# A change to a kernel

A Trainium2 kernel in raw Bass. Each change is traced through the code before it is run; then its result is given, and at the end why.

## The inputs

From the reference program:

~~~python
D_MODEL = 1024
BATCH = 1
SEQ = 1024
DEPTH = 1
DEC_BATCH = 8
DEC_SEQ = 16
PAST_LEN = 1024
CHUNK = 64
GMLP_CHUNK = 128
GMLP_WIDTH = D_MODEL // 2
GMLP_HEADS = 4
GMLP_HEAD_DIM = GMLP_WIDTH // GMLP_HEADS
SSM_WIDTH = D_MODEL - GMLP_WIDTH
SSM_GROUP = 16
SSM_GROUPS = SSM_WIDTH // SSM_GROUP
SSM_STATE = 64
MIX_WIDTH = GMLP_WIDTH + SSM_WIDTH
IN_WIDTH = 2 * GMLP_WIDTH + SSM_WIDTH
N_EXPERTS = 16
N_EXPERT_GROUPS = 4
EXPERTS_PER_GROUP = N_EXPERTS // N_EXPERT_GROUPS
TOP_K = 2
D_EXPERT = D_MODEL // 2
EPS = 1e-6
DT_MIN = 1e-3
DT_MAX = 1e-1
kernel_name = 'hybrid_gmlp_s5_moe_stream_step'
F32 = jnp.float32
~~~

The reference program's inputs, by name, type and shape:

~~~text
x_prompt: float32 [1, 1024, 1024]
x_sample: float32 [8, 16, 1024]
c_prompt: float32 [1, 1024]
c_sample: float32 [8, 1024]
state_s5_re: float32 [1, 8, 32, 64]
state_s5_im: float32 [1, 8, 32, 64]
w_ada: float32 [1, 1024, 6144]
b_ada: float32 [1, 6144]
g_norm_mix: float32 [1, 1024]
g_norm_ffn: float32 [1, 1024]
w_in: float32 [1, 1024, 1536]
gmlp_v_gain: float32 [1, 512]
gmlp_w_spatial: float32 [1, 4, 128, 128]
gmlp_b_spatial: float32 [1, 4, 128]
s5_a_re: float32 [1, 32, 64]
s5_a_im: float32 [1, 32, 64]
s5_log_dt: float32 [1, 32]
s5_b_re: float32 [1, 32, 64, 16]
s5_b_im: float32 [1, 32, 64, 16]
s5_c_re: float32 [1, 32, 16, 64]
s5_c_im: float32 [1, 32, 16, 64]
s5_d: float32 [1, 32, 16]
s5_w_glu: float32 [1, 512, 512]
s5_b_glu: float32 [1, 512]
w_out: float32 [1, 1024, 1024]
w_router: float32 [1024, 16]
b_router: float32 [16]
w_gate: float32 [1, 16, 1024, 512]
w_up: float32 [1, 16, 1024, 512]
w_down: float32 [1, 16, 512, 1024]
g_final: float32 [1024]
~~~

## The kernel

This version passes the check below. Parts that the changes do not touch are left out, as marked.

~~~python
import math
from contextlib import ExitStack
import concourse.bass as bass
from concourse import mybir
ALU = mybir.AluOpType
ACT = mybir.ActivationFunctionType
AX = mybir.AxisListType
F32 = mybir.dt.float32
I32 = mybir.dt.int32
BF16 = mybir.dt.bfloat16
F32R = mybir.dt.float32r
P = 128
D = 1024
KD = D // P
SEQ, DB, DS = 1024, 8, 16
NT = (SEQ + DB * DS) // P
TP = SEQ // P
TOK = NT * P
NC = 1 + DB
GW = D // 2
GH = 4
KG = GW // P
SG, SQ, SS = 32, 16, 64
PR = SG // 2
L = 8
CH = TOK // L
CP = SEQ // L
SB = 2
NE, NG, EG = 16, 4, 4
DE = D // 2
KE = DE // P
BN = 192
HB = BN // 2
CAP = TOK
ROUNDS = CAP // BN
EXTRA = 2 * TOK // (BN + 1)
MAXB = NE + EXTRA
SLOTS, SLW = 2 * KE + KE, D
EPS = 1e-6
PI = math.pi
TWO_PI_HI = 6.28125
TWO_PI_MID = 0.0019340515136718750
TWO_PI_LO = 2 * math.pi - TWO_PI_HI - TWO_PI_MID
assert CAP % BN == 0 and L * SQ == P
def hybrid_step(nc, x_prompt, x_sample, c_prompt, c_sample, state_re, state_im, w_ada, b_ada, g_mix, g_ffn,
# ... lines 46 to 49 left out
    with ctx:
        def sb(name, shape, dt=F32):
            return ctx.enter_context(nc.sbuf_tensor(name, shape, dt))
        def sem(name):
            return ctx.enter_context(nc.semaphore(name))
        ctx.enter_context(nc.allow_non_contiguous_dma(reason="small parameter tables"))
        ub_d = nc.dram_tensor("ub_scratch", (GW, L, CH), F32).ap()
        y_d = nc.dram_tensor("y_scratch", (GW, L, CH), F32).ap()
        h2_d = nc.dram_tensor("h2_scratch", (TOK, D), F32).ap()
        list_d = nc.dram_tensor("list_scratch", (MAXB * BN, 1), I32).ap()
        ys_d = nc.dram_tensor("expert_rows", (MAXB * BN, D), F32).ap()
        sizes = dict(RA=9216, RB=4608, RC=4608, RD=2304, RE=4608, RF=4608, RG=4096, RT=2560, RW=12288)
        arena_at = -(-nc.sbuf_base // 32) * 32
        arena = sb("arena", [P, sum(sizes.values())])
# ... lines 64 to 68 left out
        def area(region, start, *shape, parts=P):
            n = math.prod(shape)
            a = off[region] + start
            flat = arena[0:parts, a:a + n]
            if len(shape) == 1:
                return flat
            names = ["i", "j", "k", "l"][:len(shape)]
            return flat.rearrange("p (" + " ".join(names) + ") -> p " + " ".join(names),
                                  **dict(zip(names[1:], shape[1:])))
        ring = area("RW", 0, 3, KD, 512)
        hT = area("RA", 0, KD, TOK)
        H = area("RA", 0, 2, PR, CH)
        Y = area("RA", 4608, SG, CH)
        dtmp = area("RC", 0, SG, SQ)
        uT = area("RB", 0, KG, TOK)
        vn = area("RC", 0, NT, GW)
        bT = area("RC", 0, KG, TOK)
        ubT = area("RD", 0, 2, L, CH)
        U = area("RE", 0, SG, CH)
        yT = area("RE", 0, KG, L * CH)
        W = area("RF", 0, 2, PR, L + 1, SQ)
        X1 = area("RE", 0, NT, D)
        MT = area("RG", 0, SG, P)
        xin = [area("RT", 0, D), area("RT", D, D), area("RC", 0, D), area("RC", D, D)]
        rows = area("RB", 0, 2, P)
        arow = area("RB", 256, 2, P)
        srow = area("RB", 512, 2, P)
        crow = area("RB", 768, 4, P)
        wsrow = area("RB", 1280, GH, P)
        junk_x = area("RB", 2304, 512).bitcast(BF16)
        junk_h = area("RT", 2048, 512).bitcast(BF16)
        zf = area("RD", 2048, 256)
        vgain = area("RD", 1536, GW)
        bsp = area("RD", 512, GH, P)
        smp = area("RT", 1024, 6, PR, DB)
        cc = area("RT", 2048, 2, PR, SQ)
        arows = area("RD", 1024, 512, parts=NC)
        EH = area("RT", 512, 2, PR, SS)
# ... lines 107 to 110 left out
        KT = area("RE", 0, SG, P, parts=SQ)
# ... lines 112 to 123 left out
        XR = area("RB", 0, 2, D, parts=HB)
        OUT = area("RB", 2048, 2, D, parts=HB)
# ... lines 126 to 129 left out
        def rounded(name, region, start, *shape, dt=F32R):
            return nc.alloc_sbuf_tensor_at(name, [P, *shape], dt, offset=arena_at + 4 * (off[region] + start))
# ... lines 132 to 147 left out
        WO_PIECES = [(0, 0), (0, 2), (0, 4), (0, 6), (1, 4), (1, 6), (1, 0), (1, 2)]
        SLICE_ORDER = [("gate", 0), ("up", 0), ("gate", 1), ("up", 1), ("gate", 2), ("up", 2), ("gate", 3), ("up", 3)] \
            + [("down", f) for f in range(KE)]
        YA = area("RW", 0, 4, 2, D)
# ... lines 152 to 154 left out
        ident = sb("ident", [P, P])
# ... lines 156 to 163 left out
        LP = sb("LP", [P, 2, PR, L + 1])
        LR = sb("LR", [P, 2, PR, L])
# ... lines 166 to 170 left out
        dq = sb("dq", [SQ, SG])
        fs = sb("fs", [P, 2, NC, PR])
        st = sb("st", [P, 6, NT])
# ... lines 174 to 199 left out
        B = [ctx.enter_context(nc.psum_tensor(f"bank{i}", [P, 512], F32)) for i in range(8)]
# ... lines 201 to 212 left out
        S = {n: sem(n) for n in names}
        LDS = [sem(f"ld_slice{n}") for n in range(SLOTS)]
        block = ctx.enter_context(nc.Block())
        def chained(eng, s):
            count = [0]
            def link(ins):
                count[0] += 1
                ins.then_inc(s, 1)
                eng.wait_ge(s, count[0])
            return link
        def cols(w, c):
            return w.rearrange("(k p) n -> p k n", p=P)[:, :, c * 512:(c + 1) * 512]
        ORDER = [("ada", c) for c in range(4)] + [("in", 2), ("in", 1), ("in", 0)] \
            + [("ada", c) for c in range(4, 12)] + [("glu", 0), ("out", 0), ("out", 1)]
        WSRC = {"ada": w_ada[0], "in": w_in[0], "glu": w_glu[0], "out": w_out[0]}
        place = {item: n for n, item in enumerate(ORDER)}
        LDW = [S["ld_w0"], S["ld_w1"], S["ld_w2"]]
        assert [place[item] % 3 for item in (("glu", 0), ("out", 0), ("out", 1), ("in", 1))] == [0, 1, 2, 2]
        def arrived(eng, item):
            n = place[item]
            eng.wait_ge(LDW[n % 3], 16 * (n // 3 + 1))
            return ring[:, n % 3]
        def ada_bank(c):
            return B[(4 if c < 4 else 0) + c % 2]
        x_rows = x_prompt[0].rearrange("(t p) d -> t p d", p=P)
        xs_rows = x_sample.rearrange("b s d -> (b s) d")
        def x_tile(t):
            return x_rows[t] if t < TP else xs_rows
        def c_rows(eng, r, c_in):
            for h in range(2):
                for gg in range(8):
                    src = c_in[0, 16 * h + 2 * gg:16 * h + 2 * gg + 2].rearrange("a q p -> q a p")
                    eng.dma_start(crow[16 * gg:16 * gg + 16, 2 * r + h].rearrange("q (a p) -> q a p", a=2), src).then_inc(S["ld_c"], 16)
        def y_store(eng, pos):
            eng.dma_start(y_d[:, pos].rearrange("(g q) c -> q g c", q=SQ), Y[SQ * pos:SQ * pos + SQ]).then_inc(S["y_out"], 16)
        @block.sync
        def _(sp):
            sp.dma_start(rows[0:8, 0], c_prompt.rearrange("a (k p) -> (a k) p", p=P)).then_inc(S["ld_vec"], 16)
            sp.dma_start(rows[8:72, 0], c_sample.rearrange("a (k p) -> (a k) p", p=P)).then_inc(S["ld_vec"], 16)
            for n in range(3):
                kind, c = ORDER[n]
                sp.dma_start(ring[:, n], cols(WSRC[kind], c)).then_inc(LDW[n], 16)
                if n == 0:
                    sp.dma_start(rows[0:48, 1], b_ada.rearrange("a (k p) -> (a k) p", p=P)).then_inc(S["ld_mlp"], 16)
                    sp.dma_start(rows[48:56, 1], g_mix.rearrange("a (k p) -> (a k) p", p=P)).then_inc(S["ld_mlp"], 16)
                    sp.dma_start(rows[56:64, 1], g_ffn.rearrange("a (k p) -> (a k) p", p=P)).then_inc(S["ld_mlp"], 16)
                    sp.dma_start(rows[64:68, 1], b_glu.rearrange("a (k p) -> (a k) p", p=P)).then_inc(S["ld_mlp"], 16)
            for n in range(3, len(ORDER)):
                if n == place["ada", 5]:
                    sp.wait_ge(S["kt_done"], 1)
                    sp.wait_ge(S["zeroed"], 1)
                    for s in range(L):
                        sp.dma_start(MT[SQ * s:SQ * s + SQ, :, SQ * s:P], KT[:, :, 0:P - SQ * s]).then_inc(S["mt_placed"], 16)
                    sp.wait_ge(S["mt_placed"], 16 * L)
                    sp.wait_ge(S["ub_out0"], 16 * KG // 2)
                    sp.wait_ge(S["ub_out1"], 16 * KG // 2)
                    for s in range(L):
                        sp.dma_start(U[SQ * s:SQ * s + SQ], ub_d[:, s].rearrange("(g q) c -> q g c", q=SQ)).then_inc(S["u_in"], 16)
                kind, c = ORDER[n]
                sp.wait_ge(S["ring_used"], n - 2)
# ... lines 273 to 281 left out
            def slices(e, used):
                for n, (kind, f) in enumerate(SLICE_ORDER):
                    if used is not None:
                        sp.wait_ge(S["w_used"], used + n + 1)
                    if kind == "down":
                        sp.dma_start(w_raw[n], w_down[0, e].rearrange("a (f p) n -> p (a f) n", p=P)[:, f]).then_inc(LDS[n], 16)
                    else:
                        w = w_gate if kind == "gate" else w_up
                        src = w[0, e].rearrange("a (k p) n -> p (a k) n", p=P)[:, :, P * f:P * f + P]
                        sp.dma_start(w_raw[n].rearrange("p (k n) -> p k n", k=KD), src).then_inc(LDS[n], 16)
# ... lines 292 to 309 left out
        def _(gp):
# ... lines 311 to 318 left out
            g.affine_select(out=tri[:, :], in_=tri[:, :], compare_op=ALU.is_gt, fill=0.0, base=0,
                            pattern=[[1, P]], channel_multiplier=-1).then_inc(S["consts"], 1)
            gp.dma_start(arow[0:PR, 0], a_re[0].rearrange("(g a) p -> g (a p)", a=2)).then_inc(S["ld_s5"], 16)
            gp.dma_start(arow[0:PR, 1], a_im[0].rearrange("(g a) p -> g (a p)", a=2)).then_inc(S["ld_s5"], 16)
            for r, (s_in, b_in) in enumerate(((state_re, b_re), (state_im, b_im))):
                gp.dma_start(srow[:, r], s_in[0].rearrange("b (g a) p -> (b g) (a p)", a=2)).then_inc(S["ld_s5"], 16)
                gp.dma_start(bnat[:, r], b_in[0].rearrange("(g a) p q -> (a p) g q", a=2)).then_inc(S["ld_s5"], 16)
            for a in range(2):
                gp.dma_start(q[SS * a:SS * a + SS, 0], log_dt[0].rearrange("(g a) -> a g", a=2)[a].partition_broadcast(SS)).then_inc(S["ld_s5"], 16)
            gp.dma_start(dq[:, :], d_skip[0].rearrange("g q -> q g")).then_inc(S["ld_s5"], 16)
            c_rows(gp, 0, c_re)
            c_rows(gp, 1, c_im)
# ... lines 331 to 338 left out
            for s in range(PR // SB):
                sl = slice(SB * s, SB * s + SB)
                if s == 0:
                    gp.wait_ge(S["xt_ps"], NT)
                    gp.wait_ge(S["e_done"], 1)
                    gp.wait_ge(S["ub_out0"], 16 * KG // 2)
# ... lines 345 to 367 left out
            gp.dma_start(ys_d[NE * BN:MAXB * BN].rearrange("(p a) (b n) -> p (a b) n", p=64, n=256),
                         zf[0:64].unsqueeze(1).to_broadcast([64, EXTRA * BN // 64 * 4, 256])).then_inc(S["ys_zero"], 16)
            gp.wait_ge(S["list_out"], 16)
            gp.wait_ge(S["h2_out0"], 16 * 5)
            gp.wait_ge(S["h2_out1"], 16 * 4)
            def rows_of_block(first):
                gp.dma_start(idx[:, :], list_d[first].rearrange("(h p) a -> p (h a)", p=HB)).then_inc(S["idx_in"], 16)
            def gather_rows():
                for h in range(2):
                    gp.indirect_dma_start(out=XR[:, h], out_offset=None, in_=h2_d,
                                          in_offset=bass.IndirectOffsetOnAxis(ap=idx[:, h:h + 1], axis=0)).then_inc(S["rows_in"], 16)
# ... lines 379 to 396 left out
            def gather_choices(t):
                if t >= 4:
                    gp.wait_ge(S["comb_used"], t - 3)
                for k in range(2):
                    gp.indirect_dma_start(out=YA[:, t % 4, k], out_offset=None, in_=ys_d,
                                          in_offset=bass.IndirectOffsetOnAxis(ap=lst[:, k, t:t + 1], axis=0)).then_inc(S[f"comb_in{t % 4}"], 16)
# ... lines 403 to 410 left out
        @block.scalar
        def _(act):
            a = nc.scalar
            lk = chained(act, S["chain_s"])
            act.dma_start(wsrow, w_sp[0].rearrange("h i j -> i h j")).then_inc(S["ld_mlp"], 16)
            act.dma_start(wr[:, :, :], w_router.rearrange("(k p) n -> p k n", p=P)).then_inc(S["ld_mlp"], 16)
            act.dma_start(brt[:, :], b_router.partition_broadcast(P)).then_inc(S["ld_mlp"], 16)
            def x_sumsq(t):
                act.wait_ge(S[f"ld_x{t % 4}"], 16 * (t // 4 + 1))
                lk(a.activation(junk_x, xin[t % 4], ACT.Square, accum_out=st[:, 0, t:t + 1]))
                a.activation(st[:, 1, t:t + 1], st[:, 0, t:t + 1], ACT.Sqrt, scale=1.0 / D, bias=eps[:, 0:1]).then_inc(S["sq_done"], 1)
            def x_next(t):
                act.wait_ge(S["xt_ps"], t + 1)
                act.dma_start(xin[t % 4], x_tile(t + 4)).then_inc(S[f"ld_x{t % 4}"], 16)
            def modulation_rows(c):
                act.wait_ge(S["ring_used"], place["ada", c] + 1)
                if c:
                    act.wait_ge(S["ada_ps"], c)
                a.copy(arows, ada_bank(c)[0:NC, :]).then_inc(S["ada_rows"], 1)
            act.wait_ge(S["cols_t"], 1)
            a.activation(cT[:, :, :], B[0][:, 128:200].rearrange("p (j k) -> p j k", k=KD), ACT.Silu).then_inc(S["cond_done"], 1)
            for t in range(4):
                act.dma_start(xin[t], x_tile(t)).then_inc(S[f"ld_x{t}"], 16)
            act.wait_ge(S["ws_t"], 1)
            a.copy(wT[:, :, :], B[3][:, :].rearrange("p (h i) -> p h i", h=GH)).then_inc(S["ws_done"], 1)
            act.wait_ge(S["consts"], 3)
            x_sumsq(0)
            x_sumsq(1)
            modulation_rows(0)
            act.wait_ge(S["vec_t"], 1)
            a.copy(vecT[:, :], B[6][:, 0:68]).then_inc(S["cond_done"], 1)
            x_sumsq(2)
            modulation_rows(1)
            x_sumsq(3)
            x_next(0)
            modulation_rows(2)
            x_next(1)
            modulation_rows(3)
            x_sumsq(4)
            act.wait_ge(S["am_done"], 1)
            for t in range(NT):
                act.wait_ge(S["xt_ps"], t + 1)
                if 2 <= t and t + 4 < NT:
                    x_next(t)
                if t < TP:
                    for k in range(4, KD):
                        last = a.activation(hT[:, k, P * t:P * t + P], B[2 * (t % 2) + k // 4][:, P * (k % 4):P * (k % 4) + P],
                                            ACT.Identity, scale=Am[:, k, 0:1], bias=modT[:, k, 0:1])
                    last.then_inc(S["ht_sb_s"], 1)
                if t == 0 or 3 <= t and t + 3 < NT:
                    x_sumsq(5 if t == 0 else t + 3)
            act.wait_ge(S["s5_t"], 1)
            a.copy(aT[:, :, :], B[6][:, 0:32].rearrange("p (r g) -> p r g", r=2)).then_inc(S["cond_t"], 1)
            a.copy(h0[:, :, :, :], B[6][:, 128:384].rearrange("p (r b g) -> p r b g", r=2, b=DB)).then_inc(S["cond_t"], 1)
            a.copy(cc, B[7][:, :].rearrange("p (r g q) -> p r g q", r=2, g=PR)).then_inc(S["cond_t"], 1)
            act.wait_ge(S["ld_s5"], 16 * 9)
            a.activation(q[:, 1], q[:, 0], ACT.Exp).then_inc(S["dt_in"], 1)
            act.wait_ge(S["mg_in"], 1)
            a.activation(q[:, 4], q[:, 2], ACT.Exp).then_inc(S["dt_in"], 1)
            a.activation(q[:, 5], q[:, 2], ACT.Exp, scale=float(L)).then_inc(S["dt_in"], 1)
# ... lines 471 to 473 left out
            def v_weights_high(k):
                a.copy(wv_hi[:, k], wv_raw[:, k]).then_inc(S["wv_hi_done"], 1)
            def v_columns_high(t):
                if t >= 2:
                    act.wait_ge(S["v_ps"], t - 1)
                a.copy(hm_hi[:, t % 2], hT[:, :, P * t:P * t + P]).then_inc(S["hmh_done"], 1)
            for n in range(12):
                j, tb = divmod(n, 3)
                act.wait_ge(S["ub_ps"], n + 1)
                if tb == 0 and j >= 2:
                    act.wait_ge(S[f"ub_out{j % 2}"], 16 * (j // 2))
                a.copy(ubT[:, j % 2, :, 48 * tb:48 * tb + 48],
                       B[4 + n % 4][:, 0:384].rearrange("p (c s) -> p s c", s=L)).then_inc(S["ub_sb"], 1)
                if tb == 2:
                    act.wait_ge(S["ub_sb"], n + 1)
                    act.dma_start(ub_d[P * j:P * j + P], ubT[:, j % 2]).then_inc(S[f"ub_out{j % 2}"], 16)
                if n == 6:
                    act.wait_ge(S["w_table"], 1)
                    arrived(act, ("in", 1))
                if n >= 6:
                    v_weights_high(n - 6)
            v_weights_high(6)
            v_weights_high(7)
            for n in range(SG // 8):
                act.wait_ge(S["kt_ps"], n + 1)
                for o in range(2):
                    last = a.copy(KT[:, 8 * n + o:8 * n + 8:2], B[4 + 2 * (n % 2) + o][0:SQ, :].rearrange("p (g m) -> p g m", g=4))
                last.then_inc(S["kt_sb"], 1)
            act.wait_ge(S["ht_sb_v"], NT)
            v_columns_high(0)
            v_columns_high(1)
            for t in range(NT):
                act.wait_ge(S["v_ps"], t + 1)
                if t + 2 < NT:
                    v_columns_high(t + 2)
                a.activation(vn[:, t], B[4 + (12 + t) % 4][:, :], ACT.Gelu_apprx_tanh).then_inc(S["v_gelu"], 1)
            act.dma_start(vgain, v_gain[0].partition_broadcast(P)).then_inc(S["ld_gain"], 16)
            act.dma_start(bsp, b_sp[0].partition_broadcast(P)).then_inc(S["ld_gain"], 16)
            act.wait_ge(S["stats_v"], NT)
            a.activation(st[:, 2], st[:, 3], ACT.Sqrt, bias=eps[:, 0:1]).then_inc(S["std_v"], 1)
            for n in range(12):
                j, tb = divmod(n, 3)
# ... lines 516 to 555 left out
            def widen(dst, src, first):
                a.copy(dst.rearrange("p (k b s) -> p k b s", k=KD, b=DB),
                       src[:, first:first + KD, 1:NC].unsqueeze(3).to_broadcast([P, KD, DB, DS])).then_inc(S["wide_in"], 1)
            for n, (src, first) in ((1, (Af, 0)), (3, (modT, 24)), (5, (modT, 16))):
                widen(bc[:, n], src, first)
# ... lines 561 to 565 left out
            def wo_high(piece):
                h, k = WO_PIECES[piece]
                a.copy(wo_hi[h][:, k:k + 2], wo_raw[h][:, k:k + 2]).then_inc(S["wo_hi_done"], 1)
            def m_high(t):
                if t >= 2:
                    act.wait_ge(S["wo_ps"], 2 * t - 2)
                a.copy(m_hi[:, t % 2, 0:KG], uT[:, :, P * t:P * t + P])
                a.copy(m_hi[:, t % 2, KG:KD], bT[:, :, P * t:P * t + P]).then_inc(S["mh_done"], 1)
# ... lines 574 to 593 left out
            def h2_columns(t):
                act.wait_ge(S["h2t_ps"], t + 1)
                if t >= 2:
                    act.wait_ge(S["lg_ps"], t - 1)
                for h in range(2):
                    last = a.copy(h2T[:, t % 2, 4 * h:4 * h + 4], B[h][:, :].rearrange("p (k m) -> p k m", k=4))
                last.then_inc(S["h2t_sb"], 1)
                act.dma_start(h2_d[P * t:P * t + P], h2r[:, t % 2]).then_inc(S[f"h2_out{t % 2}"], 16)
            for t in range(NT):
                act.wait_ge(S["x1_done"], t + 1)
                lk(a.activation(junk_h, X1[:, t], ACT.Square, accum_out=st[:, 0, t:t + 1]))
                a.activation(st[:, 1, t:t + 1], st[:, 0, t:t + 1], ACT.Sqrt, scale=1.0 / D, bias=eps[:, 0:1]).then_inc(S["ss_done"], 1)
                if t:
                    h2_columns(t - 1)
# ... lines 608 to 620 left out
            def high_parts(i, *slots):
                for n in slots:
                    act.wait_ge(LDS[n], 16 * i + 16)
                    a.copy(w_hi[n], w_raw[n]).then_inc(S["hi_done"], 1)
# ... lines 625 to 630 left out
            def rows_to_columns(i, h):
                act.wait_ge(S["xt2_ps"], 2 * i + h + 1)
                for m in range(2):
                    last = a.copy(x_hl[:, 4 * m:4 * m + 4, 0, HB * h:HB * h + HB],
                                  B[2 * h + m][:, 0:4 * HB].rearrange("p (k n) -> p k n", k=4))
                last.then_inc(S["xh_done"], 1)
# ... lines 637 to 659 left out
            def first_choice(t):
                act.wait_ge(S[f"comb_in{t % 4}"], 32 * (t // 4) + 32)
                a.activation(YA[:, t % 4, 0], YA[:, t % 4, 0], ACT.Copy, scale=gates[:, 0, t:t + 1]).then_inc(S["comb_scaled"], 1)
            first_choice(0)
            first_choice(1)
            for t in range(NT):
                act.wait_ge(S["fin_ss"], t + 1)
                lk(a.activation(junk_h, X1[:, t], ACT.Square, accum_out=st[:, 0, t:t + 1]))
                a.activation(st[:, 1, t:t + 1], st[:, 0, t:t + 1], ACT.Sqrt, scale=1.0 / D, bias=eps[:, 0:1]).then_inc(S["fin_rs"], 1)
                if t + 2 < NT:
                    first_choice(t + 2)
                act.wait_ge(S["rs_done"], t + 1)
                if t >= 4:
                    act.wait_ge(S[f"y_done{t % 4}"], 16 * (t // 4))
                a.activation(fin[:, t % 4], X1[:, t], ACT.Copy, scale=st[:, 4, t:t + 1]).then_inc(S["fin_scaled"], 1)
        @block.tensor
        def _(pe):
            T = nc.tensor
            pe.wait_ge(S["consts"], 1)
            pe.wait_ge(S["ld_vec"], 16 * 2)
            T.transpose(B[0][:, 128:200], rows[0:72, 0], ident[0:72, 0:72]).then_inc(S["cols_t"], 1)
            pe.wait_ge(S["ld_mlp"], 16 * 7)
            for h in range(GH):
                last = T.transpose(B[3][:, P * h:P * h + P], wsrow[:, h], ident[:, :])
            last.then_inc(S["ws_t"], 1)
            def modulation(c):
                w = arrived(pe, ("ada", c))
                if c >= 2:
                    pe.wait_ge(S["ada_sb"], c - 1)
                for k in range(KD):
                    last = T.matmul(ada_bank(c)[0:NC, :], cT[:, :, k], w[:, k], start=(k == 0), stop=(k == KD - 1))
                last.then_inc(S["ring_used"], 1)
            def modulation_turned(c):
                pe.wait_ge(S["ada_rows"], c + 1)
                for j in range(4):
                    last = T.transpose(ada_bank(c)[:, NC * j:NC * j + NC], arows[:, P * j:P * j + P], ident[0:NC, 0:NC])
                last.then_inc(S["ada_ps"], 1)
            def turned(x, t, banks):
                for k in range(KD):
                    last = T.transpose(B[banks + k // 4][:, P * (k % 4):P * (k % 4) + P], x[:, P * k:P * k + P], ident[:, :])
                return last
            def x_turned(t):
                pe.wait_ge(S["x_norm"], t + 1)
                if t >= 2:
                    pe.wait_ge(S["ht_sb_v"], t - 1)
                    pe.wait_ge(S["ht_sb_s"], t - 1)
                turned(xin[t % 4], t, 2 * (t % 2)).then_inc(S["xt_ps"], 1)
            T.transpose(B[6][:, 0:68], rows[0:68, 1], ident[0:68, 0:68]).then_inc(S["vec_t"], 1)
            pe.wait_ge(S["cond_done"], 1)
            pe.wait_ge(S["ws_done"], 1)
            modulation(0)
            modulation(1)
            modulation_turned(0)
            x_turned(0)
            modulation(2)
            modulation_turned(1)
            x_turned(1)
            modulation(3)
            modulation_turned(2)
            modulation_turned(3)
            for t in range(2, NT):
                x_turned(t)
            pe.wait_ge(S["ld_s5"], 16 * 9)
            pe.wait_ge(S["ld_c"], 16 * 32)
            pe.wait_ge(S["cond_done"], 2)
            for r in range(2):
                T.transpose(B[6][:, PR * r:PR * r + PR], arow[0:PR, r], ident[0:PR, 0:PR])
# ... lines 727 to 733 left out
            for n in range(12):
                j, tb = divmod(n, 3)
                if n < 3:
                    pe.wait_ge(S["ht_sb_v"], 3 * (n + 1))
                    pe.wait_ge(S["ht_sb_s"], min(TP, 3 * (n + 1)))
                if n >= 4:
# ... lines 740 to 748 left out
            for g in range(SG):
                n, gp, lo = g // 8, g // 2, SS * (g % 2)
                if g % 8 == 0 and n >= 2:
                    pe.wait_ge(S["kt_sb"], n - 1)
                for r in range(2):
                    last = T.matmul(B[4 + 2 * (n % 2) + g % 2][0:SQ, P * (gp % 4):P * (gp % 4) + P], bb[lo:lo + SS, r, gp, :],
# ... lines 755 to 757 left out
            pe.wait_ge(S["wv_lo_done"], KD)
            pe.wait_ge(S["kt_sb"], SG // 8)
            for t in range(NT):
                if t >= 4:
# ... lines 762 to 785 left out
            def g_turned(s):
                pe.wait_ge(S["g_nat"], s + 1)
                if s >= 2:
                    pe.wait_ge(S["g_sb"], s - 1)
                for r in range(2):
                    for i in range(SB):
                        last = T.transpose(B[2 + s % 2][:, P * (SB * r + i):P * (SB * r + i) + P],
                                           gnat[:, r, i].rearrange("p l q -> p (l q)"), ident[:, :])
                last.then_inc(S["g_ps"], 1)
# ... lines 795 to 811 left out
            def mix(t):
                if t >= 2:
                    pe.wait_ge(S["mix_sb"], t - 1)
                for h in range(GH):
                    last = T.matmul(B[t % 2][:, P * h:P * h + P], vn[:, t, P * h:P * h + P], (wT if t < TP else wS)[:, h],
                                    start=True, stop=True)
                last.then_inc(S["mix_ps"], 1)
# ... lines 819 to 847 left out
            def spread(n, src, first, own, banks=0):
                if n >= 2:
                    pe.wait_ge(S["bc_sb"], min(n - 1, 6))
                if n % 2:
                    pe.wait_ge(S["wide_in"], n // 2 + 1)
                for k in range(KD):
                    col = src[:, first + k]
                    wide = col[:, 0:1].to_broadcast([P, P]) if n % 2 == 0 else own[:, P * k:P * k + P]
                    last = T.transpose(B[banks + 2 * (n % 2) + k // 4][:, P * (k % 4):P * (k % 4) + P], wide, ident[:, :])
                last.then_inc(S["bc_ps"], 1)
# ... lines 858 to 875 left out
            def h2_turn(t):
                pe.wait_ge(S["h2_rows"], t + 1)
                if t:
                    pe.wait_ge(S["h2t_sb"], t)
                turned(h2r[:, t % 2], t, 0).then_inc(S["h2t_ps"], 1)
            def router(t):
                pe.wait_ge(S["h2t_sb"], t + 1)
                for k in range(KD):
                    last = T.matmul(B[2][:, NE * t:NE * t + NE], h2T[:, t % 2, k], wr[:, k], start=(k == 0), stop=(k == KD - 1))
                last.then_inc(S["lg_ps"], 1)
# ... lines 886 to 934 left out
            def turn_rows(i):
                pe.wait_ge(S["rows_in"], 32 * i + 32)
                for h in range(2):
                    for k in range(KD):
                        last = T.transpose(B[2 * h + k // 4][:, HB * (k % 4):HB * (k % 4) + HB], XR[:, h, P * k:P * k + P],
                                           ident[0:HB, 0:HB])
                    last.then_inc(S["xt2_ps"], 1)
# ... lines 942 to 944 left out
            def products(o, w_h, w_l, k, first, last):
                T.matmul(o[:, 0:2 * BN], w_h, x_hl[:, k].rearrange("p r n -> p (r n)"), start=first, stop=False)
                return T.matmul(o[:, 0:BN], w_l, x_hl[:, k, 0], start=False, stop=last)
            def block_on_pe(i, more):
                pe.wait_ge(S["xt2_sb"], 2 * i + 2)
                for f in range(KE):
                    for m, (bank, name) in enumerate(((f % 2, "gate_ps"), (2 + f % 2, "up_ps"))):
                        n = 2 * f + m
                        pe.wait_ge(S["lo_done"], SLOTS * i + n + 1)
                        if m == 0:
                            pe.wait_ge(S["he_done"], KE * i + (f if f >= 2 else 1))
                        for k in range(KD):
                            last = products(B[bank], w_hi[n][:, P * k:P * k + P], w_lo[n][:, P * k:P * k + P], k, k == 0, k == KD - 1)
# ... lines 958 to 983 left out
        def _(dve):
            v = nc.vector
            lk = chained(dve, S["chain_v"])
            def tt(o, a, b, op):
                return v.tensor_tensor(o, a, b, op)
            dve.wait_ge(S["ws_done"], 1)
            v.memset(wT[64:P, :, 0:64], 0.0).then_inc(S["ws_done"], 1)
            def cmul(o, x, y, t):
                lk(tt(t[0], x[0], y[0], ALU.mult))
                lk(tt(t[1], x[1], y[1], ALU.mult))
                lk(tt(o[0], t[0], t[1], ALU.subtract))
                lk(tt(t[0], x[0], y[1], ALU.mult))
                lk(tt(t[1], x[1], y[0], ALU.mult))
                lk(tt(o[1], t[0], t[1], ALU.add))
            def modulation(c):
                dve.wait_ge(S["ada_ps"], c + 1)
                tt(modT[:, 4 * c:4 * c + 4], ada_bank(c)[:, 0:4 * NC].rearrange("p (j c) -> p j c", j=4),
                   vecT[:, 4 * c:4 * c + 4].unsqueeze(2).to_broadcast([P, 4, NC]), ALU.add).then_inc(S["ada_sb"], 1)
            def x_normalised(t):
                dve.wait_ge(S["sq_done"], t + 1)
                lk(v.reciprocal(st[:, 4, t:t + 1], st[:, 1, t:t + 1]))
                v.tensor_scalar(xin[t % 4], xin[t % 4], st[:, 4, t:t + 1], None, ALU.mult).then_inc(S["x_norm"], 1)
            x_normalised(0)
            x_normalised(1)
            dve.wait_ge(S["cond_done"], 2)
            for c in range(4):
                modulation(c)
                if c < 2:
                    x_normalised(c + 2)
            x_normalised(4)
            dve.wait_ge(S["ada_sb"], 4)
            v.scalar_tensor_tensor(out=Am[:, :, :], in0=modT[:, 8:16], scalar=1.0,
                                   in1=vecT[:, 48:56].unsqueeze(2).to_broadcast([P, KD, NC]),
                                   op0=ALU.add, op1=ALU.mult).then_inc(S["am_done"], 1)
            for t in range(NT):
                dve.wait_ge(S["xt_ps"], t + 1)
                dve.wait_ge(S["am_done"], 1)
                if t < TP:
                    for k in range(4):
                        last = v.tensor_scalar(hT[:, k, P * t:P * t + P], B[2 * (t % 2) + k // 4][:, P * (k % 4):P * (k % 4) + P],
                                               Am[:, k, 0:1], modT[:, k, 0:1], ALU.mult, ALU.add)
                else:
                    for k in range(KD):
                        src = B[2 * (t % 2) + k // 4][:, P * (k % 4):P * (k % 4) + P].rearrange("p (b s) -> p b s", b=DB)
                        o = hT[:, k, P * t:P * t + P].rearrange("p (b s) -> p b s", b=DB)
                        lk(tt(o, src, Am[:, k, 1:NC].unsqueeze(2).to_broadcast([P, DB, DS]), ALU.mult))
                        last = tt(o, o, modT[:, k, 1:NC].unsqueeze(2).to_broadcast([P, DB, DS]), ALU.add)
                last.then_inc(S["ht_sb_v"], 1)
                if t == 0 or 3 <= t and t + 3 < NT:
                    x_normalised(5 if t == 0 else t + 3)
            dve.wait_ge(S["cond_t"], 3)
            dve.wait_ge(S["dt_in"], 1)
            tt(q[:, 2], aT[:, 0], q[:, 1], ALU.mult).then_inc(S["mg_in"], 1)
            lk(tt(q[:, 3], aT[:, 1], q[:, 1], ALU.mult))
            lk(v.tensor_scalar(q[:, 10], q[:, 3], 1.0 / (2 * PI), None, ALU.mult))
            lk(v.tensor_copy(qi[:, :], q[:, 10]))
            lk(v.tensor_copy(q[:, 10], qi[:, :]))
            for part in (TWO_PI_HI, TWO_PI_MID, TWO_PI_LO):
                lk(v.scalar_tensor_tensor(out=q[:, 3], in0=q[:, 10], scalar=-part, in1=q[:, 3], op0=ALU.mult, op1=ALU.add))
            def wrap(x):
                for op, lim, add in ((ALU.is_gt, PI, -2 * PI), (ALU.is_lt, -PI, 2 * PI)):
                    lk(v.tensor_scalar(q[:, 10], x, lim, add, op, ALU.mult))
                    lk(tt(x, x, q[:, 10], ALU.add))
# ... lines 1047 to 1069 left out
            def square(c, s, t0, t1):
                lk(tt(t0, c, c, ALU.mult))
                lk(tt(t1, s, s, ALU.mult))
                lk(v.scalar_tensor_tensor(out=s, in0=s, scalar=2.0, in1=c, op0=ALU.mult, op1=ALU.mult))
                lk(tt(c, t0, t1, ALU.subtract))
                lk(tt(t0, c, c, ALU.mult))
                lk(tt(t1, s, s, ALU.mult))
                lk(tt(t0, t0, t1, ALU.add))
                lk(v.tensor_scalar(t0, t0, -0.5, 1.5, ALU.mult, ALU.add))
                lk(tt(c, c, t0, ALU.mult))
                lk(tt(s, s, t0, ALU.mult))
# ... lines 1081 to 1096 left out
            cmul((bb[:, 0], bb[:, 1]), (bnat[:, 0], bnat[:, 1]), coef,
                 tuple(wtmp2[:, :, r, :] for r in range(2)))
            wide = [P, PR, L + 1, SQ]
            lam = tuple(LP[:, r].unsqueeze(3).to_broadcast(wide) for r in range(2))
            cx = tuple(cc[:, r].unsqueeze(2).to_broadcast(wide) for r in range(2))
            lk(tt(wtmp, lam[0], cx[0], ALU.mult))
            lk(tt(wtmp2, lam[1], cx[1], ALU.mult))
            lk(tt(W[:, 0], wtmp, wtmp2, ALU.subtract))
            lk(tt(wtmp, lam[1], cx[0], ALU.mult))
            lk(tt(wtmp2, lam[0], cx[1], ALU.mult))
            v.scalar_tensor_tensor(out=W[:, 1], in0=wtmp, scalar=-1.0, in1=wtmp2, op0=ALU.mult,
                                   op1=ALU.subtract).then_inc(S["w_table"], 1)
            for k in range(KD):
                dve.wait_ge(S["wv_hi_done"], k + 1)
                tt(wv_lo[:, k], wv_raw[:, k], wv_hi[:, k], ALU.subtract).then_inc(S["wv_lo_done"], 1)
            dve.wait_ge(S["kt_sb"], 4)
            dve.wait_ge(S["ld_s5"], 16 * 9)
            dd = dtmp[0:SQ]
            lk(tt(dd, ident[0:SQ, 0:SQ].unsqueeze(1).to_broadcast([SQ, SG, SQ]), dq[:, :].unsqueeze(2).to_broadcast([SQ, SG, SQ]), ALU.mult))
            tt(KT[:, :, 0:SQ], KT[:, :, 0:SQ], dd, ALU.add).then_inc(S["kt_done"], 1)
            def v_columns_low(t):
                dve.wait_ge(S["hmh_done"], t + 1)
                tt(hm_lo[:, t % 2], hT[:, :, P * t:P * t + P], hm_hi[:, t % 2], ALU.subtract).then_inc(S["hml_done"], 1)
            for r in range(2):
                dve.wait_ge(S[f"ub_out{r}"], 16 * KG // 2)
            v_columns_low(0)
            v_columns_low(1)
            for t in range(NT):
                if t + 2 < NT:
                    v_columns_low(t + 2)
                dve.wait_ge(S["v_gelu"], t + 1)
                lk(v.bn_stats(bn6[:, t % 2], vn[:, t]))
                lk(v.bn_aggr(mv[:, t], bn6[:, t % 2]))
                v.tensor_copy(st[:, 3, t:t + 1], mv[:, t, 1:2]).then_inc(S["stats_v"], 1)
            dve.wait_ge(S["std_v"], 1)
            dve.wait_ge(S["ld_gain"], 32)
            lk(v.reciprocal(st[:, 5], st[:, 2]))
            for t in range(NT):
                lk(v.tensor_scalar(vn[:, t], vn[:, t], mv[:, t, 0:1], st[:, 5, t:t + 1], ALU.subtract, ALU.mult))
                last = tt(vn[:, t], vn[:, t], vgain, ALU.mult)
            last.then_inc(S["v_done"], 1)
            E = tuple(H[:, r, :, 0:P] for r in range(2))
# ... lines 1139 to 1218 left out
            def wo_low(piece):
                h, k = WO_PIECES[piece]
                dve.wait_ge(S["wo_hi_done"], piece + 1)
                tt(wo_lo[h][:, k:k + 2], wo_raw[h][:, k:k + 2], wo_hi[h][:, k:k + 2], ALU.subtract).then_inc(S["wo_lo_done"], 1)
            def m_low(t):
                dve.wait_ge(S["mh_done"], t + 1)
                sl = slice(P * t, P * t + P)
                tt(u_lo[:, :, sl], uT[:, :, sl], m_hi[:, t % 2, 0:KG], ALU.subtract)
                tt(b_lo[:, :, sl], bT[:, :, sl], m_hi[:, t % 2, KG:KD], ALU.subtract).then_inc(S["ml_done"], 1)
# ... lines 1228 to 1265 left out
            def low_parts(i, *slots):
                for n in slots:
                    dve.wait_ge(S["hi_done"], SLOTS * i + n + 1)
                    tt(w_lo[n], w_raw[n], w_hi[n], ALU.subtract).then_inc(S["lo_done"], 1)
# ... lines 1270 to 1284 left out
            def rank(o, x, t, w):
                for i in range(4):
                    lk(v.memset(o[:, :, i], float(i)))
                for d in (1, 2, 3):
                    lk(tt(t[:, :, 0:4 - d], x[:, :, d:4], x[:, :, 0:4 - d], ALU.is_gt))
                    lk(tt(o[:, :, 0:4 - d], o[:, :, 0:4 - d], t[:, :, 0:4 - d], ALU.add))
                    lk(tt(o[:, :, d:4], o[:, :, d:4], t[:, :, 0:4 - d], ALU.subtract))
# ... lines 1292 to 1337 left out
            for c in range(0, 2 * NT, 3):
                tt(at_place[:, c:c + 3], places[:, :].unsqueeze(1).to_broadcast([P, 3, BN]),
                   pos[:, c:c + 3].unsqueeze(2).to_broadcast([P, 3, BN]), ALU.is_equal).then_inc(S["place_done"], 1)
            low_parts(0, 0, 1)
            dve.wait_ge(S["list_ps"], 1)
# ... lines 1343 to 1367 left out
            def both_halves(o, bank):
                return v.tensor_reduce(o, bank[:, 0:2 * BN].rearrange("p (r n) -> p n r", r=2), AX.X, ALU.add)
            def columns_low(i, h):
                dve.wait_ge(S["xh_done"], 2 * i + h + 1)
                for m in range(2):
                    sl = slice(HB * h, HB * h + HB)
                    last = tt(x_hl[:, 4 * m:4 * m + 4, 1, sl], B[2 * h + m][:, 0:4 * HB].rearrange("p (k n) -> p k n", k=4),
                              x_hl[:, 4 * m:4 * m + 4, 0, sl], ALU.subtract)
                last.then_inc(S["xt2_sb"], 1)
# ... lines 1377 to 1419 left out
            def combined(t):
                dve.wait_ge(S["comb_scaled"], t + 1)
                y0, y1 = YA[:, t % 4, 0], YA[:, t % 4, 1]
                lk(v.scalar_tensor_tensor(out=y0, in0=y1, scalar=gates[:, 1, t:t + 1], in1=y0, op0=ALU.mult, op1=ALU.add))
                lk(tt(y0, y0, gfb[:, 0 if t < TP else 1], ALU.mult))
                tt(X1[:, t], X1[:, t], y0, ALU.add).then_inc(S["fin_ss"], 1)
            combined(0)
            for t in range(NT):
# ... lines 1428 to 1431 left out
                dve.wait_ge(S["fin_rs"], t + 1)
                v.reciprocal(st[:, 4, t:t + 1], st[:, 1, t:t + 1]).then_inc(S["rs_done"], 1)
_INS = ['x_prompt', 'x_sample', 'c_prompt', 'c_sample', 'state_s5_re', 'state_s5_im', 'w_ada', 'b_ada', 'g_norm_mix',
        'g_norm_ffn', 'w_in', 'gmlp_v_gain', 'gmlp_w_spatial', 'gmlp_b_spatial', 's5_a_re', 's5_a_im', 's5_log_dt',
        's5_b_re', 's5_b_im', 's5_c_re', 's5_c_im', 's5_d', 's5_w_glu', 's5_b_glu', 'w_out', 'w_router', 'b_router',
        'w_gate', 'w_up', 'w_down', 'g_final']
_OUTS = [(1, SEQ, D), (DB, DS, D), (1, 1, SG, SS), (1, 1, SG, SS), (1, DB, SG, SS), (1, DB, SG, SS), (1, DB, DS, GW)]
def kernel(**inputs):
# ... lines 1440 to 1445 left out
    for name in _INS:
        a = _np.ascontiguousarray(inputs[name])
        arrays[f"in_{name}_dram"] = a
        args.append(nc.dram_tensor(f"in_{name}_dram", a.shape, _mybir.dt.from_np(a.dtype), kind="ExternalInput").ap())
    for i, shape in enumerate(_OUTS):
        args.append(nc.dram_tensor(f"out_{i}_dram", shape, _mybir.dt.float32, kind="ExternalOutput").ap())
# ... lines 1452 to 1455 left out
~~~

## The check

Each version is built for the chip and then run in the instruction-level simulator with its race detector on. The run must end, and the outputs must be finite and agree with the reference within bounds. A version can fail by a data race, a semaphore race, a deadlock, NaN or inf, wrong values, a read of memory that it has not written, or a refusal by the build. The simulator fills memory that was never written with NaN and refuses most reads of bytes that still belong to an earlier tile.

## Change 1, to the kernel above

~~~diff
--- before.py
+++ after.py
@@ -89,7 +89,7 @@
         W = area("RF", 0, 2, PR, L + 1, SQ)
         X1 = area("RE", 0, NT, D)
         MT = area("RG", 0, SG, P)
-        xin = [area("RT", 0, D), area("RT", D, D), area("RC", 0, D), area("RC", D, D)]
+        xin = [area(r, D * n, D) for r, n in (("RT", 0), ("RT", 1), ("RC", 0), ("RC", 1), ("RE", 0), ("RE", 1), ("RE", 2), ("RE", 3))]
         rows = area("RB", 0, 2, P)
         arow = area("RB", 256, 2, P)
         srow = area("RB", 512, 2, P)
@@ -417,11 +417,12 @@
             act.dma_start(brt[:, :], b_router.partition_broadcast(P)).then_inc(S["ld_mlp"], 16)
             def x_sumsq(t):
                 act.wait_ge(S[f"ld_x{t % 4}"], 16 * (t // 4 + 1))
-                lk(a.activation(junk_x, xin[t % 4], ACT.Square, accum_out=st[:, 0, t:t + 1]))
+                lk(a.activation(junk_x, xin[t % 8], ACT.Square, accum_out=st[:, 0, t:t + 1]))
                 a.activation(st[:, 1, t:t + 1], st[:, 0, t:t + 1], ACT.Sqrt, scale=1.0 / D, bias=eps[:, 0:1]).then_inc(S["sq_done"], 1)
-            def x_next(t):
-                act.wait_ge(S["xt_ps"], t + 1)
-                act.dma_start(xin[t % 4], x_tile(t + 4)).then_inc(S[f"ld_x{t % 4}"], 16)
+            def x_load(t):
+                if t >= 8:
+                    act.wait_ge(S["xt_ps"], t - 7)
+                act.dma_start(xin[t % 8], x_tile(t)).then_inc(S[f"ld_x{t % 4}"], 16)
             def modulation_rows(c):
                 act.wait_ge(S["ring_used"], place["ada", c] + 1)
                 if c:
@@ -435,30 +436,32 @@
             a.copy(wT[:, :, :], B[3][:, :].rearrange("p (h i) -> p h i", h=GH)).then_inc(S["ws_done"], 1)
             act.wait_ge(S["consts"], 3)
             x_sumsq(0)
+            x_load(4)
             x_sumsq(1)
+            x_load(5)
             modulation_rows(0)
             act.wait_ge(S["vec_t"], 1)
             a.copy(vecT[:, :], B[6][:, 0:68]).then_inc(S["cond_done"], 1)
             x_sumsq(2)
+            x_load(6)
             modulation_rows(1)
             x_sumsq(3)
-            x_next(0)
+            x_load(7)
+            x_sumsq(4)
             modulation_rows(2)
-            x_next(1)
+            x_sumsq(5)
+            x_load(8)
             modulation_rows(3)
-            x_sumsq(4)
             act.wait_ge(S["am_done"], 1)
             for t in range(NT):
                 act.wait_ge(S["xt_ps"], t + 1)
-                if 2 <= t and t + 4 < NT:
-                    x_next(t)
                 if t < TP:
                     for k in range(4, KD):
                         last = a.activation(hT[:, k, P * t:P * t + P], B[2 * (t % 2) + k // 4][:, P * (k % 4):P * (k % 4) + P],
                                             ACT.Identity, scale=Am[:, k, 0:1], bias=modT[:, k, 0:1])
                     last.then_inc(S["ht_sb_s"], 1)
-                if t == 0 or 3 <= t and t + 3 < NT:
-                    x_sumsq(5 if t == 0 else t + 3)
+                if t + 6 < NT:
+                    x_sumsq(t + 6)
             act.wait_ge(S["s5_t"], 1)
             a.copy(aT[:, :, :], B[6][:, 0:32].rearrange("p (r g) -> p r g", r=2)).then_inc(S["cond_t"], 1)
             a.copy(h0[:, :, :, :], B[6][:, 128:384].rearrange("p (r b g) -> p r b g", r=2, b=DB)).then_inc(S["cond_t"], 1)
@@ -494,14 +497,15 @@
                     v_weights_high(n - 6)
             v_weights_high(6)
             v_weights_high(7)
+            act.wait_ge(S["ht_sb_v"], NT)
+            v_columns_high(0)
+            v_columns_high(1)
             for n in range(SG // 8):
                 act.wait_ge(S["kt_ps"], n + 1)
                 for o in range(2):
                     last = a.copy(KT[:, 8 * n + o:8 * n + 8:2], B[4 + 2 * (n % 2) + o][0:SQ, :].rearrange("p (g m) -> p g m", g=4))
                 last.then_inc(S["kt_sb"], 1)
-            act.wait_ge(S["ht_sb_v"], NT)
-            v_columns_high(0)
-            v_columns_high(1)
+            act.wait_ge(S["kt_done"], 1)
             for t in range(NT):
                 act.wait_ge(S["v_ps"], t + 1)
                 if t + 2 < NT:
@@ -678,10 +682,6 @@
             pe.wait_ge(S["consts"], 1)
             pe.wait_ge(S["ld_vec"], 16 * 2)
             T.transpose(B[0][:, 128:200], rows[0:72, 0], ident[0:72, 0:72]).then_inc(S["cols_t"], 1)
-            pe.wait_ge(S["ld_mlp"], 16 * 7)
-            for h in range(GH):
-                last = T.transpose(B[3][:, P * h:P * h + P], wsrow[:, h], ident[:, :])
-            last.then_inc(S["ws_t"], 1)
             def modulation(c):
                 w = arrived(pe, ("ada", c))
                 if c >= 2:
@@ -703,12 +703,16 @@
                 if t >= 2:
                     pe.wait_ge(S["ht_sb_v"], t - 1)
                     pe.wait_ge(S["ht_sb_s"], t - 1)
-                turned(xin[t % 4], t, 2 * (t % 2)).then_inc(S["xt_ps"], 1)
+                turned(xin[t % 8], t, 2 * (t % 2)).then_inc(S["xt_ps"], 1)
+            pe.wait_ge(S["cond_done"], 1)
+            modulation(0)
+            pe.wait_ge(S["ld_mlp"], 16 * 7)
+            for h in range(GH):
+                last = T.transpose(B[3][:, P * h:P * h + P], wsrow[:, h], ident[:, :])
+            last.then_inc(S["ws_t"], 1)
             T.transpose(B[6][:, 0:68], rows[0:68, 1], ident[0:68, 0:68]).then_inc(S["vec_t"], 1)
-            pe.wait_ge(S["cond_done"], 1)
+            modulation(1)
             pe.wait_ge(S["ws_done"], 1)
-            modulation(0)
-            modulation(1)
             modulation_turned(0)
             x_turned(0)
             modulation(2)
@@ -1002,15 +1006,13 @@
             def x_normalised(t):
                 dve.wait_ge(S["sq_done"], t + 1)
                 lk(v.reciprocal(st[:, 4, t:t + 1], st[:, 1, t:t + 1]))
-                v.tensor_scalar(xin[t % 4], xin[t % 4], st[:, 4, t:t + 1], None, ALU.mult).then_inc(S["x_norm"], 1)
+                v.tensor_scalar(xin[t % 8], xin[t % 8], st[:, 4, t:t + 1], None, ALU.mult).then_inc(S["x_norm"], 1)
             x_normalised(0)
             x_normalised(1)
             dve.wait_ge(S["cond_done"], 2)
             for c in range(4):
                 modulation(c)
-                if c < 2:
-                    x_normalised(c + 2)
-            x_normalised(4)
+                x_normalised(c + 2)
             dve.wait_ge(S["ada_sb"], 4)
             v.scalar_tensor_tensor(out=Am[:, :, :], in0=modT[:, 8:16], scalar=1.0,
                                    in1=vecT[:, 48:56].unsqueeze(2).to_broadcast([P, KD, NC]),
@@ -1029,8 +1031,8 @@
                         lk(tt(o, src, Am[:, k, 1:NC].unsqueeze(2).to_broadcast([P, DB, DS]), ALU.mult))
                         last = tt(o, o, modT[:, k, 1:NC].unsqueeze(2).to_broadcast([P, DB, DS]), ALU.add)
                 last.then_inc(S["ht_sb_v"], 1)
-                if t == 0 or 3 <= t and t + 3 < NT:
-                    x_normalised(5 if t == 0 else t + 3)
+                if t + 6 < NT:
+                    x_normalised(t + 6)
             dve.wait_ge(S["cond_t"], 3)
             dve.wait_ge(S["dt_in"], 1)
             tt(q[:, 2], aT[:, 0], q[:, 1], ALU.mult).then_inc(S["mg_in"], 1)
@@ -1109,11 +1111,6 @@
             for k in range(KD):
                 dve.wait_ge(S["wv_hi_done"], k + 1)
                 tt(wv_lo[:, k], wv_raw[:, k], wv_hi[:, k], ALU.subtract).then_inc(S["wv_lo_done"], 1)
-            dve.wait_ge(S["kt_sb"], 4)
-            dve.wait_ge(S["ld_s5"], 16 * 9)
-            dd = dtmp[0:SQ]
-            lk(tt(dd, ident[0:SQ, 0:SQ].unsqueeze(1).to_broadcast([SQ, SG, SQ]), dq[:, :].unsqueeze(2).to_broadcast([SQ, SG, SQ]), ALU.mult))
-            tt(KT[:, :, 0:SQ], KT[:, :, 0:SQ], dd, ALU.add).then_inc(S["kt_done"], 1)
             def v_columns_low(t):
                 dve.wait_ge(S["hmh_done"], t + 1)
                 tt(hm_lo[:, t % 2], hT[:, :, P * t:P * t + P], hm_hi[:, t % 2], ALU.subtract).then_inc(S["hml_done"], 1)
@@ -1121,6 +1118,11 @@
                 dve.wait_ge(S[f"ub_out{r}"], 16 * KG // 2)
             v_columns_low(0)
             v_columns_low(1)
+            dve.wait_ge(S["kt_sb"], 4)
+            dve.wait_ge(S["ld_s5"], 16 * 9)
+            dd = dtmp[0:SQ]
+            lk(tt(dd, ident[0:SQ, 0:SQ].unsqueeze(1).to_broadcast([SQ, SG, SQ]), dq[:, :].unsqueeze(2).to_broadcast([SQ, SG, SQ]), ALU.mult))
+            tt(KT[:, :, 0:SQ], KT[:, :, 0:SQ], dd, ALU.add).then_inc(S["kt_done"], 1)
             for t in range(NT):
                 if t + 2 < NT:
                     v_columns_low(t + 2)
~~~

### Trace

1. The diff, hunk by hunk.
 - `xin` grows from four slots to eight; slots 4 to 7 are `RE` words 0 to 4095.
 - ACT: `x_sumsq` indexes `t % 8`; `x_next` becomes `x_load`, still on the four semaphores `ld_x{t % 4}`.
 - ACT: new order of loads, square sums and `modulation_rows`; the tile loop calls `x_sumsq(t + 6)` for t = 0, 1, 2.
 - ACT: `v_columns_high(0)` and `(1)` move ahead of the KT copies, and a `kt_done` wait precedes the gelu loop.
 - PE: the `wsrow` transposes (bank 3) move behind `modulation(0)`; `modulation(1)` goes before the `ws_done` wait; `x_turned` indexes `t % 8`.
 - DVE: `x_normalised` indexes `t % 8`, in a new order; the `dd`/KT diagonal block moves behind `v_columns_low(1)`.

2. Can one `ld_x` semaphore have two DMAs in flight? The Trainium skill's DMA page warns that a count can be filled by a later DMA's early engines. `ld_x0` serves tiles 0, 4, 8. `x_load(4)` follows `x_sumsq(0)`, which waited for 16. `x_load(8)` follows `x_sumsq(4)`, which waited for 32. Tiles 5, 6, 7 are issued after `x_sumsq(1)`, `(2)`, `(3)`. Each semaphore therefore has one DMA outstanding, and the thresholds 16, 32, 48 from `16 * (t // 4 + 1)` are exact.

3. Is a slot overwritten while in use? Only tile 8 reuses a slot, slot 0. `x_load(8)` waits `xt_ps` >= 8 - 7 = 1, the increment of `x_turned(0)`. That transpose waited `x_norm` >= 1, which waited `sq_done` >= 1. ACT read, DVE write and PE read of tile 0 are all behind that wait.

4. Which accesses meet `RE` 0 to 4095? KT (`RE` 0, 16 partitions) is written by ACT only after `kt_ps`, which PE increments after all nine `x_turned`; ACT has also waited `xt_ps` up to 9. DVE's tile loop waits `xt_ps` 9 before its S5 tables, so a DVE temporary there would be late enough. U is loaded by SP after `kt_done`; yT and X1 are later. The region ends at 4608, so four slots of 1024 fit. The definition of `bnat`, which GpSimd loads early, is left out; no printed line puts it in `RE`.

5. Does the opening still run through? PE: `cols_t` needs only `ld_vec` and `consts`; ACT makes `cond_done` 1; `modulation(0)` needs ring slot 0 and that count. Then `ld_mlp` 112 is seven DMAs, four by SP and three by ACT, none waiting on PE. `ws_t` and `vec_t` follow, then `modulation(1)`. ACT waits `ws_t`, copies `wT`, sums tiles 0 and 1, runs `modulation_rows(0)` on `ring_used` 1, then `vec_t`. PE's `ws_done` wait is met by the ACT copy. No wait points back.

6. Next trips. PE `modulation(2)` needs `ada_sb` 1: DVE `modulation(0)`, after `cond_done` 2 and `ada_ps` 1. DVE `x_normalised(2)` needs `sq_done` 3, before ACT's `modulation_rows(1)`. PE `modulation_turned(1)` needs `ada_rows` 2; ACT gives that after `ring_used` 2 and `ada_ps` 1. ACT then sums 3 and 4 and waits `ring_used` 3 and `ada_ps` 2 for row 2. DVE `modulation(1)` gives `ada_sb` 2 for PE `modulation(3)`. ACT's `x_load(8)` wait on `xt_ps` 1 precedes row 3; `x_turned(0)` came on PE before `modulation(2)`, so it is met. `modulation_turned(3)` gets row 3's count, DVE finishes `modulation(3)` and `x_normalised(5)` on `sq_done` 6. This closes without a cycle.

7. Tile loop. After trip t = 0 ACT sums tile 6 and DVE normalises it; t = 1 does 7, t = 2 does 8. ACT's trip 0 needs `xt_ps` 1 and `am_done`, and for tile 6 its load on `ld_x2`. PE `x_turned(6)` waits `x_norm` 7, produced after DVE's trip 0; `x_turned(8)` needs `x_norm` 9, after trip 2. Tiles 0 to 8 are each normalised once in order, so the counts mean what they say.

8. PSUM banks with the new PE order. `modulation(0)` and `(1)` use banks 4 and 5, the `wsrow` transposes bank 3, the vectors bank 6. `x_turned(0)` overwrites banks 0 and 1; bank 0's reader raised `cond_done` 1, waited earlier. `x_turned(1)` overwrites bank 3, whose reader raised `ws_done`, waited before it. Bank 6 is rewritten after `cond_done` 2. `modulation(2)` takes bank 4 after `ada_sb` 1. No two engines meet in a bank.

9. The earlier `v_columns_high`. It keeps `ht_sb_v` >= 9, so DVE's part of `hT` is complete; ACT wrote the rest itself, and its `ub_ps` waits follow PE's wait for `ht_sb_s` 8. The placement of `hm_hi` is left out. Could it cover something that the KT matmuls read? They read `bb`, and W by the left-out continuation; v products run later and concurrently with the MT and U loads. ACT already passed `w_table` at n = 6, so table temporaries are dead. KT copies take `RE`, which U refills while hm tiles are still live, so `hm_hi` sharing that space would already conflict in the passing order. Nothing printed shows a new conflict; the placement is not seen.

10. The later `dd` block. `dtmp` is `RC` 0 to 511 and `vn[:, 0]` is the same words. Formerly `hml_done` came after `kt_done`, so gelu was behind it. Now PE can finish tile 0 of v before `dd` is done; would gelu race with it? The added `act.wait_ge(S["kt_done"], 1)` stands before the loop, and `lk` orders `dd`'s write before its reader, whose completion raises `kt_done`. The race is closed.

11. Does that wait deadlock? DVE reaches `dd` after `ub_out0/1` (ACT's earlier DMAs), `hmh_done` 2 (issued before the KT copies) and `kt_sb` 4. ACT finishes four rounds of KT copies on `kt_ps`, which PE produces before its `wv_lo_done` wait. ACT then waits `kt_done`, with nothing owed to DVE. In the v loop DVE's `v_columns_low(2)` waits `hmh_done` 3, which ACT gives after `v_ps` 1; that rests on `hml_done` already issued. SP waits `kt_done` before ada 5, and nothing in this chain needs that load. No cycle appears.

12. Operands: slots are plain fp32 SBUF slices of 1024, legal for ACT, DVE and PE as before. `hm_lo` is written after DVE's `ub_out` waits, which kept their place ahead of it.

13. Weighing: no printed line yields a fault. The riskiest access is gelu into `vn[:, 0]` over `dtmp`, closed by the new `kt_done` wait; next come the `RE` slots, bounded by the `xt_ps` waits. What remains is unseen placement of `bnat` and `hm_hi`. The forecast is a pass.

Verdict before the run: it passes the check (chance of passing: 82 in 100).

### Result

The version passed the check.

## Why change 1 passed

A near version failed with a data race:

~~~text
RaceCondition: Single-core race (core 0)
WRITE(arena) without proper synchronization with prior op READ(arena) which is DVE instruction #198, but this WRITE is only synchronized with DVE instructions through #195.
Prior Instruction I-4355 : DVE TensorTensor wait:S[chain_v]>=129 out=[dt.float32@arena_set+20736:[[48896, 16], [128, 32], [1, 16]]] in=[dt.float32@arena_set+20736:[[48896, 16], [128, 32], [1, 16]], dt.float32@arena_set+13824:[[48896, 16], [1, 512]]] op=AluOpType.add  update:S[kt_done]++1
[cut]
~~~

From that version to this one:

~~~diff
--- before.py
+++ after.py
@@ -506,4 +506,5 @@
                     last = a.copy(KT[:, 8 * n + o:8 * n + 8:2], B[4 + 2 * (n % 2) + o][0:SQ, :].rearrange("p (g m) -> p g m", g=4))
                 last.then_inc(S["kt_sb"], 1)
+            act.wait_ge(S["kt_done"], 1)
             for t in range(NT):
                 act.wait_ge(S["v_ps"], t + 1)
~~~

The place most easily broken is the start of `RC`. `dtmp = area("RC", 0, SG, SQ)` and `vn = area("RC", 0, NT, GW)` share it, so the Gelu into `vn[:, 0]` overwrites the 512 words where `dd` sits on 16 partitions.

Before the change the `dd` block stood ahead of every `v_columns_low`. It now stands after `v_columns_low(1)`, so `hml_done` 1 no longer implies that `dd` has been read.

The near version lacked `act.wait_ge(S["kt_done"], 1)` before the gelu loop, and that is its only difference. Its message names the prior READ as the DVE add of `dd` into KT: its input at 13824 is `RC` (9216 + 4608) and its output at 20736 is `RE`. The WRITE's own line is cut; it is likely the first Gelu. That write was ordered only through DVE #195, while the add is #198. In DVE order this fits `v_columns_low(0)`, `v_columns_low(1)`, the `dd` multiply and the add as #195 to #198 (likely).

The rule comes from the message: a write must be ordered after the earlier read. The add raises `kt_done` on completion, so the restored wait gives that order. The wait closes no cycle: `kt_sb` 4 and `hmh_done` 2 are both issued by ACT before it.

The trace in hindsight. The forecast was right. Step 10 decided it: it found `dtmp` under `vn[:, 0]` and the added `kt_done` wait, which is the race the near version ran into. Step 11 rightly cleared the wait of a cycle.

Steps 4 and 9 rested on left-out placements of `bnat` and `hm_hi`; step 9's remark on `U` and the hm tiles was inference. Step 10's "Formerly hml_done came after kt_done, so gelu was behind it" needs PE's left-out wait on `hml_done`; the message's #195 fits it. The pass settles these doubts for the simulator; the chip was not run.

To carry over. When a block that uses a scratch area is moved later past the semaphore that implicitly ordered it, check which later writer reuses those words and that it is still ordered after the moved block's completion, as the `kt_done` wait does here.
